# Transformer trunk with attention, dense FFN, mLSTM and top-2 expert mixture

A Trainium2 kernel in raw Bass, and a series of changes to it. Each change is traced through the code, then its result is given.

The kernel runs attention, a dense feed-forward layer, an mLSTM layer and a mixture of eight experts over 256 tokens. The sync engine streams weight chunks into six raw slots; the scalar engine writes a high half and the vector engine a low half into three split slots, and the tensor engine multiplies both. Each expert segment takes 42 chunks in seven blocks of 512 hidden units; up to three overflow segments follow the eight main ones. Per block the scalar engine writes `g_act`, the vector engine forms `h_row`, and the tensor engine transposes it and accumulates the down product. Counting semaphores such as `used`, `hi_made`, `lo_made`, `e_silu`, `e_h`, `comb_mm` and `comb_add` order the engines.

## The inputs

The reference program's inputs, by name, type and shape:

~~~text
x: float32 [1, 256, 1024]
mix_norm_even: float32 [1, 1024]
w_in_attn: float32 [1, 1024, 3072]
rel_bias: float32 [1, 8, 513]
w_out_attn: float32 [1, 1024, 1024]
ffn_norm_even: float32 [1, 1024]
w_dense_gate: float32 [1, 1024, 2816]
w_dense_up: float32 [1, 1024, 2816]
w_dense_down: float32 [1, 2816, 1024]
mix_norm_odd: float32 [1, 1024]
w_in_mlstm: float32 [1, 1024, 3080]
conv_w: float32 [1, 4, 1024]
conv_b: float32 [1, 1024]
b_igate: float32 [1, 4]
b_fgate: float32 [1, 4]
mh_norm_g: float32 [1, 1024]
w_out_mlstm: float32 [1, 1024, 1024]
ffn_norm_odd: float32 [1, 1024]
w_router: float32 [1, 1024, 8]
w_exp_gate: float32 [1, 8, 1024, 3584]
w_exp_up: float32 [1, 8, 1024, 3584]
w_exp_down: float32 [1, 8, 3584, 1024]
final_norm_g: float32 [1024]
~~~

## The kernel

This version passes the check below. Parts that the changes do not touch are left out, as marked.

~~~python
from contextlib import ExitStack
import concourse.bass as bass
from concourse import mybir
ALU = mybir.AluOpType
ACT = mybir.ActivationFunctionType
AX = mybir.AxisListType
F32 = mybir.dt.float32
F32R = mybir.dt.float32r
BF16 = mybir.dt.bfloat16
I32 = mybir.dt.int32
U32 = mybir.dt.uint32
P = 128
T = 256
TT = T // P
D = 1024
KT = D // P
HD = 64
NPAIR = 4
CHUNK = 64
FF = 2816
FB = 256
NFB = FF // FB
MLH = 4
MLV = 256
REL = 256
NE = 8
FE = 3584
EB = 512
NEB = FE // EB
EPS = 1e-6
NEG = -1e30
CAP = 15.0
FAR = 1000.0
W = 2048
NRAW = 6
NSPL = 3
C_OUT = 12
C_FFN = C_OUT + 4
C_MLIN = C_FFN + 3 * NFB
C_MLOUT = C_MLIN + 12
C_EXP = C_MLOUT + 4
PER_EXP = 6 * NEB
assert PER_EXP % NRAW == 0 and NRAW % NSPL == 0
V_MIXE, V_FFNE, V_MIXO, V_FFNO, V_MH, V_CB, V_CW = 0, 8, 16, 24, 32, 40, 48
NVEC = 80
def raw_slot(c):
    return c % NRAW
def split_slot(c):
    return c % NSPL
def expert_base(e):
    return e * PER_EXP
def trunk(nc, x, mix_norm_even, w_in_attn, rel_bias, w_out_attn, ffn_norm_even, w_dense_gate,
# ... lines 53 to 55 left out
    with ExitStack() as ctx:
        def sb(name, shape, dt=F32):
            return ctx.enter_context(nc.sbuf_tensor(name, shape, dt))
        def sem(name):
            return ctx.enter_context(nc.semaphore(name))
# ... lines 61 to 136 left out
        ps = ctx.enter_context(nc.psum_tensor("ps", [P, 8, 512], F32))
# ... lines 138 to 173 left out
        pick_ok, gathered, pickw_ok, pickw_tr, spread_ok = (sem(n) for n in (
            "pick_ok", "gathered", "pickw_ok", "pickw_tr", "spread_ok"))
        e_silu, e_h, e_tr, e_hi, e_lo, y_out, comb_mm, comb_add = (sem(n) for n in (
            "e_silu", "e_h", "e_tr", "e_hi", "e_lo", "y_out", "comb_mm", "comb_add"))
        fin_ok = sem("fin_ok")
        block = ctx.enter_context(nc.Block())
        G_EXP = 20
        def up_pos(n):
            return C_FFN + 1 if n == 0 else C_FFN + 3 * n
        def down_pos(n):
            return C_FFN + 4 + 3 * n if n < NFB - 1 else C_MLIN - 1
        def chunk_no(r, e=0, it=0):
            return C_EXP + r + e * PER_EXP + it * 6
        def raw_round(r, e=0, it=0):
            c = C_EXP + r
            return (c // NRAW + 1) * 16 + e * (PER_EXP // NRAW * 16) + it * 16
        FIRST = 4
        LAST = PER_EXP - 2
        @block.sync
        def _(sp):
            def load(c, src, shape):
                if c >= NRAW:
                    sp.wait_ge(lo_made, c - NRAW + 1)
                dst = raw[:, raw_slot(c), :].rearrange("p (a n) -> p a n", a=shape)
                sp.dma_start(dst, src).then_inc(raw_full[raw_slot(c)], 16)
            def rows(w, k0, k1, c0, c1):
                return w.rearrange("o (k p) n -> p (o k) n", p=P)[:, k0:k1, c0:c1]
# ... lines 201 to 248 left out
            def expert_loads(seg, expert):
                def one(r, kind, a, j, it):
                    sp.wait_ge(lo_made, chunk_no(r, seg, it) - (NRAW - 1))
                    if kind == "d":
                        src = w_exp_down.rearrange("o e (j k p) d -> p (o e) j k d", p=P, k=4)
# ... lines 254 to 264 left out
                for r, (kind, a) in enumerate([("g", 0), ("g", 1), ("u", 0), ("u", 1)]):
                    one(r, kind, a, 0, 0)
                with sp.Fori(0, NEB - 1) as it:
                    for k, (kind, a) in enumerate([("g", 0), ("g", 1), ("u", 0), ("u", 1)]):
                        one(FIRST + k, kind, a, it + 1, it)
                    for a in range(2):
                        one(FIRST + 4 + a, "d", a, it, it)
                for a in range(2):
                    one(LAST + a, "d", a, NEB - 1, 0)
            with sp.Fori(0, NE) as e:
                expert_loads(e, e)
# ... lines 276 to 287 left out
        def _(pool):
            n = [0]
            def done(ins):
                n[0] += 1
                ins.then_inc(pool_step, 1)
                pool.wait_ge(pool_step, n[0])
# ... lines 294 to 310 left out
                                    base=0, pattern=[[-1, P]], channel_multiplier=1))
            done(pool.affine_select(out=before[:, :], in_=before[:, :], compare_op=ALU.is_gt, fill=0.0,
                                    base=0, pattern=[[1, P]], channel_multiplier=-1))
            done(pool.affine_select(out=causal[:, :], in_=causal[:, :], compare_op=ALU.is_ge, fill=NEG,
                                    base=0, pattern=[[1, P]], channel_multiplier=-1))
            done(pool.affine_select(out=head_sel[:, :, :], in_=head_sel[:, :, :], compare_op=ALU.not_equal,
                                    fill=1.0, base=0, pattern=[[-1, MLH], [0, P]], channel_multiplier=1))
            pool.iota(slot_no[:, :], pattern=[[1, P]], base=0, channel_multiplier=0,
                      allow_small_or_imprecise_dtypes=True).then_inc(consts, 1)
            pool.dma_start(gate_w[:, :, :], w_in_mlstm.rearrange("o (k p) n -> p (o k) n", p=P)[:, :, 3072:3080]).then_inc(small_in, 16)
            pool.dma_start(router_w[:, :, :], w_router.rearrange("o (k p) n -> p (o k) n", p=P)).then_inc(small_in, 16)
            pool.dma_start(gate_b[:, 0:4], bass.AP(tensor=b_igate.tensor, offset=0, ap=[[0, P], [1, 4]])).then_inc(small_in, 16)
            pool.dma_start(gate_b[:, 4:8], bass.AP(tensor=b_fgate.tensor, offset=0, ap=[[0, P], [1, 4]])).then_inc(small_in, 16)
            pool.wait_ge(bias_in, 32)
            done(pool.memset(bias_t[0:CHUNK, :, 0:CHUNK], NEG))
            pool.memset(bias_t[0:CHUNK, :, P:P + CHUNK], NEG).then_inc(bias_ok, 1)
            def diag(buf, s):
                for a in range(2):
                    v = buf[:, s, a, :]
                    for q in (0, T):
                        ins = pool.affine_select(out=v[:, q:q + P], in_=v[:, q:q + P], compare_op=ALU.is_gt,
                                                 fill=0.0, base=0, pattern=[[1, P]], channel_multiplier=-1)
                return ins
            for i in range(0, 2 * NPAIR + 2):
                if i < 2 * NPAIR and i % 2 == 0:
                    pool.wait_ge(sp_ok, i // 2 + 1)
                    diag(work, i // 2 % 2).then_inc(spm_ok, 1)
                if 1 <= i < 2 * NPAIR and (i - 1) % 2 == 0:
                    pool.wait_ge(wexp_ok, (i - 1) // 2 + 1)
                    diag(work2, 0).then_inc(w_ok, 1)
            pool.wait_ge(h_ok, 12)
            pool.dma_start(final_g, bass.AP(tensor=final_norm_g.tensor, offset=0,
                                            ap=[[0, P], [1, D]])).then_inc(final_in, 16)
        @block.scalar
        def _(act):
            cursor = [0]
            steps = [0]
            def hi(c):
                act.wait_ge(raw_full[raw_slot(c)], 16 * (c // NRAW + 1))
                if c >= NSPL:
                    act.wait_ge(used, c - NSPL + 1)
                act.activation(w_hi[:, split_slot(c), :], raw[:, raw_slot(c), :], ACT.Copy).then_inc(hi_made, 1)
            def hi_upto(n):
                while cursor[0] < n:
                    hi(cursor[0])
                    cursor[0] += 1
            def hi_loop(c, it, stride_chunks=6):
                act.wait_ge(raw_full[raw_slot(c)], it * 16 + 16 * (c // NRAW + 1))
                act.wait_ge(used, it * 6 + (c - NSPL + 1))
                act.activation(w_hi[:, split_slot(c), :], raw[:, raw_slot(c), :], ACT.Copy).then_inc(hi_made, 1)
            def link(ins):
                steps[0] += 1
                ins.then_inc(act_step, 1)
                act.wait_ge(act_step, steps[0])
            def norm(n):
                for i in range(TT):
                    act.activation(junk[:, i, :], h[:, i, :], ACT.Square,
                                   accum_out=sumsq[:, n, i:i + 1]).then_inc(squared, 1)
                act.wait_ge(squared, TT * (n + 1))
                act.activation(root[:, n, :], sumsq[:, n, :], ACT.Sqrt, bias=eps_c[:, 0:1],
                               scale=1.0 / D).then_inc(rooted, 1)
            def gained_hi(g, dst):
                act.wait_ge(gain_ok, g + 1)
                act.activation(dst, gained[:, g % 2, :].rearrange("p (k t) -> p k t", t=P), ACT.Copy).then_inc(ghi_ok, 1)
            def norm_hi(g0):
                for i in range(TT):
                    for b in range(2):
                        gained_hi(g0 + 2 * i + b, xt_hi[:, 4 * b:4 * b + 4, i * P:(i + 1) * P])
# ... lines 379 to 385 left out
            for b in range(6):
                hi_upto(min(2 * b + 4, C_OUT))
                if b in (0, 3):
                    act.wait_ge(used, 2 * b + 2)
                    act.activation(qk[:, (0, 0, 0, 8)[b]:(0, 0, 0, 8)[b] + 4, :], ps[:, 4 * (b % 2):4 * (b % 2) + 4, 0:T],
                                   ACT.Copy, scale=HD ** -0.5).then_inc(q_out, 1)
            hi_upto(C_OUT + 3)
            for i in range(2 * NPAIR + 2):
                if i < 2 * NPAIR:
                    u, z = i // 2, 2 * (i % 2)
                    if i % 2 == 0:
# ... lines 397 to 402 left out
                    else:
# ... lines 404 to 410 left out
                        ins.then_inc(pexp_ok, 1)
                if 1 <= i <= 2 * NPAIR and (i - 1) % 2 == 0:
                    j = i - 1
                    act.wait_ge(b_done, j + 1)
# ... lines 415 to 426 left out
            def d_silu_step(n_par):
                act.activation(dense_s[:, :, :], ps[:, 0:2, 0:T], ACT.Silu).then_inc(d_silu, 1)
            def d_step(n, it=0, up=True, down=True, nxt=True):
                if up:
                    hi_loop(C_FFN + 2 + 3 * n + 1, it)
                act.wait_ge(used, it * 6 + up_pos(n) + 1)
                if n:
                    act.wait_ge(d_h, it * 2 + n)
                act.activation(dense_s[:, :, :], ps[:, 0:2, 0:T], ACT.Silu).then_inc(d_silu, 1)
                act.wait_ge(d_h, it * 2 + n + 1)
                if n >= 2:
                    act.wait_ge(used, it * 6 + down_pos(n - 2) + 1)
                act.activation(ffn_hi[:, n % 2, :, :], dense_h[:, :, :], ACT.Copy).then_inc(d_hi, 1)
                if down:
# ... lines 441 to 456 left out
            for b in range(6):
                hi_upto(min(C_MLIN + 2 * b + 4, C_MLOUT))
                if b < 2:
                    act.wait_ge(used, C_MLIN + 2 * b + 2)
                    act.activation(padded[:, 4 * b:4 * b + 4, 3:259], ps[:, 4 * (b % 2):4 * (b % 2) + 4, 0:T],
                                   ACT.Copy).then_inc(mevac_a, 1)
                elif b >= 4:
                    act.wait_ge(used, C_MLIN + 2 * b + 2)
                    act.activation(osig[:, :, 512 * (b - 4):512 * (b - 4) + 512], ps[:, 4 * (b % 2):4 * (b % 2) + 2, :],
                                   ACT.Sigmoid).then_inc(osig_ok, 1)
# ... lines 467 to 469 left out
            for k in range(8):
                act.wait_ge(conv_ok, k + 1)
                act.activation(conv_o[:, k, :], conv_o[:, k, :], ACT.Silu, bias=vec_t[:, V_CB + k:V_CB + k + 1]).then_inc(qk_ok, 1)
            act.wait_ge(gate_a, 1)
            act.activation(gates[:, :, 4:8], gates[:, :, 4:8], ACT.Exp, scale=-CAP).then_inc(gate_a, 1)
# ... lines 475 to 477 left out
            act.activation(rows_x[:, :], rows_x[:, :], ACT.Exp).then_inc(gate_a, 1)
            for g in range(MLH):
                b = 2 * (g % 2) + 1
                act.wait_ge(s_mm, g + 1)
                act.wait_ge(gate_d, 5)
                if g >= 2:
                    act.wait_ge(pt2_ok, g - 1)
                act.activation(work2[:, g % 2, 0, 0:T], ps[:, b, 0:T], ACT.Exp, bias=cols_a[:, 0, 0, g:g + 1])
                act.activation(work2[:, g % 2, 0, T:384], ps[:, b, T:384], ACT.Exp,
                               bias=cols_a[:, 0, 1, g:g + 1]).then_inc(e_ok, 1)
            for g in range(MLH):
                act.wait_ge(hrow_ok, 2 * g + 2)
                for i in range(TT):
                    act.activation(qk[:, 2 * g + i, :], xn[:, i, g * MLV:(g + 1) * MLV], ACT.Square,
                                   accum_out=head_ss[:, 2 * g + i:2 * g + i + 1]).then_inc(hss_ok, 1)
            act.wait_ge(hss_ok, 8)
            act.activation(head_root[:, :], head_ss[:, :], ACT.Sqrt, bias=eps_c[:, 0:1], scale=1.0 / MLV).then_inc(hroot_ok, 1)
            norm_hi(12)
            hi_upto(C_EXP)
            hi_upto(C_EXP + 3)
            act.wait_ge(h_ok, 12)
            norm(3)
            norm_hi(16)
            act.wait_ge(r_d, 1)
            for i in range(TT):
                ins = act.activation(pair_e[:, i:i + 1], top8[:, i, 1:2], ACT.Exp, bias=ntop[:, i:i + 1])
            ins.then_inc(r_a, 1)
            act.activation(head_ss[:, 0:1], head_ss[:, 0:1], ACT.Silu)
            def seg_hi(r, seg, it=0):
                c = C_EXP + r
                act.wait_ge(raw_full[raw_slot(c)], raw_round(r, seg, it))
                act.wait_ge(used, chunk_no(r, seg, it) - (NSPL - 1))
                act.activation(w_hi[:, split_slot(c), :], raw[:, raw_slot(c), :], ACT.Copy).then_inc(hi_made, 1)
            def seg_hidden_hi(blk):
                act.wait_ge(e_tr, blk + 1)
                act.activation(exp_hi, ps[:, 2, :].rearrange("p (m t) -> p m t", m=4), ACT.Copy).then_inc(e_hi, 1)
            def seg_gather_hi(g):
                for b in range(2):
                    act.wait_ge(gain_ok, g + (b + 1))
                    act.activation(slots_hi[:, 4 * b:4 * b + 4, :], gained[:, b, :].rearrange("p (k t) -> p k t", t=P),
                                   ACT.Copy).then_inc(ghi_ok, 1)
            def segment(seg, main):
                seg_hi(3, seg)
                act.wait_ge(pickw_tr, seg + 1)
                act.activation(spread[:, :, :], ps[:, 7, 0:T].rearrange("p (i t) -> p i t", i=TT), ACT.Copy).then_inc(spread_ok, 1)
                act.wait_ge(used, chunk_no(FIRST, seg))
                act.wait_ge(e_h, seg * NEB + 1)
                act.activation(g_act, ps[:, 0, :], ACT.Silu).then_inc(e_silu, 1)
                with act.Fori(0, NEB - 1) as it:
                    blk = seg * NEB + it
                    for k in range(4):
                        seg_hi(FIRST + k, seg, it)
                    seg_hidden_hi(blk)
                    seg_hi(FIRST + 4, seg, it)
                    seg_hi(FIRST + 5, seg, it)
                    act.wait_ge(used, chunk_no(FIRST + 4, seg, it))
                    act.wait_ge(e_h, blk + 2)
                    act.activation(g_act, ps[:, 0, :], ACT.Silu).then_inc(e_silu, 1)
                seg_hi(LAST, seg)
                seg_hi(LAST + 1, seg)
                seg_hidden_hi(seg * NEB + (NEB - 1))
                if main:
                    with act.If(seg < NE - 1):
                        seg_hi(PER_EXP, seg)
                    seg_gather_hi(seg * 2 + (G_EXP + 2))
                    with act.If(seg < NE - 1):
                        seg_hi(PER_EXP + 1, seg)
                act.wait_ge(used, chunk_no(PER_EXP, seg))
                act.activation(y_seg.rearrange("p (a n) -> p a n", a=2), ps[:, 3:5, :], ACT.Copy).then_inc(y_out, 1)
                if main:
                    with act.If(seg < NE - 1):
                        seg_hi(PER_EXP + 2, seg)
            seg_gather_hi(G_EXP)
            with act.Fori(0, NE) as e:
                segment(e, True)
            act.wait_ge(table_ok, 1)
            n_over = act.value_load(over_i[0:1, 3:4], min_val=0, max_val=3)
            with act.Fori(0, 3) as j:
                with act.If(n_over > j):
                    seg_gather_hi(j * 2 + (G_EXP + 2 * (NE + 1)))
                    for r in range(3):
                        seg_hi(r, j + NE)
                    segment(j + NE, False)
            act.wait_ge(h_ok, 13)
            norm(4)
        @block.vector
        def _(dve):
            cursor = [0]
            steps = [0]
            def lo_at(c):
                dve.tensor_tensor(w_lo[:, split_slot(c), :], raw[:, raw_slot(c), :],
                                  w_hi[:, split_slot(c), :].bitcast(F32), ALU.subtract).then_inc(lo_made, 1)
            def lo_upto(n):
                while cursor[0] < n:
                    dve.wait_ge(hi_made, cursor[0] + 1)
                    lo_at(cursor[0])
                    cursor[0] += 1
            def lo_loop(c, it):
                dve.wait_ge(hi_made, it * 6 + (c + 1))
                lo_at(c)
            def link(ins):
                steps[0] += 1
                ins.then_inc(dve_step, 1)
                dve.wait_ge(dve_step, steps[0])
            def norm(n):
                dve.wait_ge(rooted, n + 1)
                link(dve.reciprocal(rstd[:, n, :], root[:, n, :]))
                for i in range(TT):
                    dve.tensor_scalar(xn[:, i, :], h[:, i, :], rstd[:, n, i:i + 1], None, ALU.mult).then_inc(xn_ok, 1)
            def gain(g, v, b, bank):
                out = gained[:, g % 2, :].rearrange("p (k t) -> p k t", t=P)
                dve.wait_ge(turned, g + 1)
                dve.tensor_tensor(out, ps[:, bank, :].rearrange("p (k t) -> p k t", t=P),
                                  vec_t[:, v + 4 * b:v + 4 * b + 4].unsqueeze(2).to_broadcast([P, 4, P]),
                                  ALU.mult).then_inc(gain_ok, 1)
            def gained_lo(g, dst_lo, dst_hi):
                dve.wait_ge(ghi_ok, g + 1)
                dve.tensor_tensor(dst_lo, gained[:, g % 2, :].rearrange("p (k t) -> p k t", t=P),
                                  dst_hi.bitcast(F32), ALU.subtract).then_inc(glo_ok, 1)
            def norm_split(g0, v):
                def lo_of(q):
                    i, b = q // 2, q % 2
                    gained_lo(g0 + q, xt_lo[:, 4 * b:4 * b + 4, i * P:(i + 1) * P],
                              xt_hi[:, 4 * b:4 * b + 4, i * P:(i + 1) * P])
# ... lines 602 to 611 left out
            def add_h(src_bank, i, n, wait):
                dve.tensor_tensor(h[:, i, 512 * n:512 * n + 512], h[:, i, 512 * n:512 * n + 512],
                                  ps[:, src_bank, :], ALU.add).then_inc(h_ok, 1)
            dve.memset(share[:, :, 8:9], 0.0).then_inc(e_h, 1)
            dve.memset(pair_e[:, :], 0.0).then_inc(comb_add, 1)
            dve.wait_ge(vec_ok, 1)
            norm(0)
            lo_upto(3)
            norm_split(0, V_MIXE)
            for b in range(6):
                lo_upto(min(2 * b + 4, C_OUT))
                if b in (1, 4):
                    dve.wait_ge(used, 2 * b + 2)
                    d = 4 if b == 1 else 12
                    dve.tensor_copy(qk[:, d:d + 4, :], ps[:, 4 * (b % 2):4 * (b % 2) + 4, 0:T]).then_inc(kv_out, 1)
                if b in (2, 5):
                    dve.wait_ge(used, 2 * b + 2)
                    dve.tensor_copy(v_attn[:, b // 3, :, :], ps[:, 4 * (b % 2):4 * (b % 2) + 2, :]).then_inc(kv_out, 1)
            lo_upto(C_OUT + 3)
            for i in range(2 * NPAIR + 2):
                if i < 2 * NPAIR:
                    u, z = i // 2, 2 * (i % 2)
                    if i % 2 == 0:
# ... lines 635 to 639 left out
                    else:
# ... lines 641 to 659 left out
                        ins.then_inc(p_ok, 1)
                if 1 <= i <= 2 * NPAIR and (i - 1) % 2 == 1:
                    j = i - 1
                    dve.wait_ge(b_done, j + 1)
# ... lines 664 to 673 left out
            for n in range(2):
                for i in range(TT):
                    dve.wait_ge(used, C_OUT + 2 * n + 2)
                    add_h(2 * n + i, i, n, None)
            lo_upto(C_FFN + 3)
# ... lines 679 to 703 left out
            for q in range(4):
                dve.wait_ge(used, C_MLIN)
                add_h(4 + q, q // 2, q % 2, None)
            lo_upto(C_MLIN + 3)
# ... lines 708 to 717 left out
            for b in range(6):
                lo_upto(min(C_MLIN + 2 * b + 4, C_MLOUT))
                if b in (2, 3):
                    dve.wait_ge(used, C_MLIN + 2 * b + 2)
                    for i in range(TT):
                        ins = dve.tensor_copy(vrow[:, i, 2 * (b - 2):2 * (b - 2) + 2, 0:MLV],
# ... lines 724 to 781 left out
            for n in range(2):
                for i in range(TT):
                    dve.wait_ge(used, C_MLOUT + 2 * n + 2)
                    add_h(4 + 2 * n + i, i, n, None)
            lo_upto(C_EXP + 3)
# ... lines 787 to 821 left out
            def make_pick(table, e, dst=pick):
                for i in range(TT):
                    ins = dve.tensor_scalar(pick[:, i, :], slot_no[:, :], table[:, i, bass.ds(e, 1)], None, ALU.is_equal)
                ins.then_inc(pick_ok, 1)
            def make_pick_w(table, e):
                for i in range(TT):
                    ins = dve.tensor_scalar(pick_w[:, i, :], slot_no[:, :], table[:, i, bass.ds(e, 1)],
                                            share[:, i, bass.ds(e, 1)], ALU.is_equal, ALU.mult)
                ins.then_inc(pickw_ok, 1)
            def seg_lo(r, seg, it=0):
                dve.wait_ge(hi_made, chunk_no(r, seg, it) + 1)
                lo_at(C_EXP + r)
            def seg_gather(g, n):
                for b in range(2):
                    dve.wait_ge(gathered, n * 2 + (b + 1))
                    dve.tensor_tensor(gained[:, b, :].rearrange("p (k t) -> p k t", t=P),
                                      ps[:, 5 + b, :].rearrange("p (k t) -> p k t", t=P),
                                      vec_t[:, V_FFNO + 4 * b:V_FFNO + 4 * b + 4].unsqueeze(2).to_broadcast([P, 4, P]),
                                      ALU.mult).then_inc(gain_ok, 1)
                for b in range(2):
                    dve.wait_ge(ghi_ok, g + (b + 1))
                    dve.tensor_tensor(slots_lo[:, 4 * b:4 * b + 4, :], gained[:, b, :].rearrange("p (k t) -> p k t", t=P),
                                      slots_hi[:, 4 * b:4 * b + 4, :].bitcast(F32), ALU.subtract).then_inc(glo_ok, 1)
            def seg_hidden(blk):
                dve.wait_ge(e_silu, blk + 1)
                dve.tensor_tensor(h_row, g_act, ps[:, 1, :], ALU.mult).then_inc(e_h, 1)
            def seg_hidden_lo(blk):
                dve.wait_ge(e_hi, blk + 1)
                dve.tensor_tensor(exp_lo, ps[:, 2, :].rearrange("p (m t) -> p m t", m=4), exp_hi.bitcast(F32),
                                  ALU.subtract).then_inc(e_lo, 1)
            def segment(seg, main, expert, table):
                seg_lo(3, seg)
                make_pick_w(table, expert)
                if main:
                    make_pick(table, expert + 1)
                seg_hidden(seg * NEB)
                with dve.Fori(0, NEB - 1) as it:
                    blk = seg * NEB + it
                    for k in range(4):
                        seg_lo(FIRST + k, seg, it)
                    seg_hidden_lo(blk)
                    seg_lo(FIRST + 4, seg, it)
                    seg_lo(FIRST + 5, seg, it)
                    seg_hidden(blk + 1)
                seg_lo(LAST, seg)
                seg_lo(LAST + 1, seg)
                seg_hidden_lo(seg * NEB + (NEB - 1))
                if main:
                    with dve.If(seg < NE - 1):
                        seg_lo(PER_EXP, seg)
                    seg_gather(seg * 2 + (G_EXP + 2), seg + 1)
                    with dve.If(seg < NE - 1):
                        seg_lo(PER_EXP + 1, seg)
                        seg_lo(PER_EXP + 2, seg)
                dve.wait_ge(comb_add, seg * 4 + 1)
                for q, bank in enumerate((5, 6, 7, 2)):
                    i, n = q // 2, q % 2
                    dve.wait_ge(comb_mm, seg * 4 + (q + 1))
                    v = h[:, i, 512 * n:512 * n + 512]
                    dve.tensor_tensor(v, v, ps[:, bank, :], ALU.add).then_inc(comb_add, 1)
            dve.wait_ge(dve_step, steps[0])
            make_pick(slot_of, 0)
            seg_gather(G_EXP, 0)
            with dve.Fori(0, NE) as e:
                segment(e, True, e, slot_of)
            n_over = dve.value_load(over_i[0:1, 3:4], min_val=0, max_val=3)
            with dve.Fori(0, 3) as j:
                with dve.If(n_over > j):
                    expert = dve.value_load(over_i[0:1, bass.ds(j, 1)], min_val=0, max_val=NE - 1)
                    make_pick(slot_of2, expert)
                    seg_gather(j * 2 + (G_EXP + 2 * (NE + 1)), j + (NE + 1))
                    for r in range(3):
                        seg_lo(r, j + NE)
                    segment(j + NE, False, expert, slot_of2)
            dve.drain()
            dve.tensor_copy(share1[:, 0, 0:1], h[:, 0, 0:1]).then_inc(h_ok, 1)
            dve.wait_ge(final_in, 16)
            dve.wait_ge(rooted, 5)
            link(dve.reciprocal(rstd[:, 4, :], root[:, 4, :]))
            for i in range(TT):
                dve.scalar_tensor_tensor(out=xn[:, i, :], in0=h[:, i, :], scalar=rstd[:, 4, i:i + 1],
                                         in1=final_g, op0=ALU.mult, op1=ALU.mult).then_inc(fin_ok, 1)
        @block.tensor
        def _(pe):
            def x_still(out, hi_l, lo_l, wh, wl, start, stop):
                pe.matmul(out, hi_l, wl, start=start, stop=False, skip_group_check=True)
                pe.matmul(out, hi_l, wh, start=False, stop=False, skip_group_check=True)
                return pe.matmul(out, lo_l, wh, start=False, stop=stop, skip_group_check=True)
            def w_still(out, wh, wl, xh, xl, start, stop):
                pe.matmul(out, wl, xh, start=start, stop=False, skip_group_check=True)
                pe.matmul(out, wh, xl, start=False, stop=False, skip_group_check=True)
                return pe.matmul(out, wh, xh, start=False, stop=stop, skip_group_check=True)
            def halves(c, a):
                s = split_slot(c)
                return (w_hi[:, s, :].rearrange("p (a n) -> p a n", a=a), w_lo[:, s, :].rearrange("p (a n) -> p a n", a=a))
            def turn_rows(n_ready, sem_ready, banks=(0, 1, 2, 3)):
                for i in range(TT):
                    pe.wait_ge(sem_ready, n_ready + i + 1)
                    for k in range(KT):
                        ins = pe.transpose(ps[:, banks[2 * i + k // 4], (k % 4) * P:(k % 4 + 1) * P],
                                           xn[:, i, k * P:(k + 1) * P], ident[:, :])
                        if k % 4 == 3:
                            ins.then_inc(turned, 1)
# ... lines 925 to 928 left out
            def in_proj(c0, b, turned_form):
                base = 4 * (b % 2)
                for a in range(2):
                    pe.wait_ge(lo_made, c0 + a + 1)
                    wh, wl = halves(c0 + a, 4)
                    if turned_form:
                        for m in range(4):
                            for k in range(4):
                                ins = w_still(ps[:, base + m, 0:T], wh[:, k, m * P:(m + 1) * P], wl[:, k, m * P:(m + 1) * P],
                                              xt_hi[:, 4 * a + k, :], xt_lo[:, 4 * a + k, :],
                                              a == 0 and k == 0, a == 1 and k == 3)
                    else:
                        for i in range(TT):
                            for k in range(4):
                                ins = x_still(ps[:, base + i, :], xt_hi[:, 4 * a + k, i * P:(i + 1) * P],
                                              xt_lo[:, 4 * a + k, i * P:(i + 1) * P], wh[:, k, :], wl[:, k, :],
                                              a == 0 and k == 0, a == 1 and k == 3)
                    ins.then_inc(used, 1)
            def out_proj(c0, base):
                for n in range(2):
                    for a in range(2):
                        c = c0 + 2 * n + a
                        pe.wait_ge(lo_made, c + 1)
                        wh, wl = halves(c, 4)
                        for i in range(TT):
                            for k in range(4):
                                ins = x_still(ps[:, base + 2 * n + i, :], xt_hi[:, 4 * a + k, i * P:(i + 1) * P],
                                              xt_lo[:, 4 * a + k, i * P:(i + 1) * P], wh[:, k, :], wl[:, k, :],
                                              a == 0 and k == 0, a == 1 and k == 3)
                        ins.then_inc(used, 1)
            pe.wait_ge(glo_ok, 4)
            for b in range(6):
# ... lines 961 to 964 left out
            pe.wait_ge(kv_out, 4)
            for i in range(2 * NPAIR + 2):
                if i < 2 * NPAIR:
                    u, z = i // 2, 2 * (i % 2)
                    if i % 2 == 0:
# ... lines 970 to 984 left out
                    ins.then_inc(z_done, 1)
                if 1 <= i <= 2 * NPAIR:
                    j = i - 1
                    u, z = j // 2, 2 * (j % 2)
# ... lines 989 to 1002 left out
                if i >= 2:
# ... lines 1004 to 1015 left out
                    ins.then_inc(o_done, 1)
            pe.wait_ge(olo_ok, 2 * NPAIR)
            out_proj(C_OUT, 0)
            turn_rows(2, xn_ok)
            pe.wait_ge(glo_ok, 8)
            def d_up(n, it=0):
                if n:
                    pe.wait_ge(d_h, it * 2 + n)
                for q, c in enumerate((up_pos(n) - 1, up_pos(n))):
                    pe.wait_ge(lo_made, it * 6 + c + 1)
                    wh, wl = halves(c, KT)
                    for m in range(2):
                        for k in range(KT):
                            ins = w_still(ps[:, 2 * q + m, 0:T], wh[:, k, m * P:(m + 1) * P], wl[:, k, m * P:(m + 1) * P],
                                          xt_hi[:, k, :], xt_lo[:, k, :], k == 0, k == KT - 1)
                    ins.then_inc(used, 1)
            def d_down(n, it=0, first=False, last=False):
                c = down_pos(n)
                pe.wait_ge(lo_made, it * 6 + c + 1)
                pe.wait_ge(d_lo, it * 2 + n + 1)
                wh, wl = halves(c, 2)
                for i in range(TT):
                    for m in range(2):
                        for k in range(2):
                            ins = x_still(ps[:, 4 + 2 * i + m, :], ffn_hi[:, n % 2, k, i * P:(i + 1) * P],
                                          ffn_lo[:, n % 2, k, i * P:(i + 1) * P], wh[:, k, 512 * m:512 * m + 512],
                                          wl[:, k, 512 * m:512 * m + 512], first and k == 0, last and k == 1)
                ins.then_inc(used, 1)
            d_up(0)
            d_up(1)
# ... lines 1046 to 1056 left out
            def narrow(w, c0):
                for i in range(TT):
                    for k in range(KT):
                        for x, src in enumerate((xt_hi, xt_lo)):
                            ins = pe.matmul(ps[:, 7, c0 + 8 * i:c0 + 8 * i + 8], src[:, k, i * P:(i + 1) * P].bitcast(F32),
                                            w[:, k, :], start=(k == 0 and x == 0), stop=(k == KT - 1 and x == 1))
                return ins
            narrow(gate_w, 0).then_inc(gate_mm, 1)
# ... lines 1065 to 1121 left out
            def gather(n, seg):
                pe.wait_ge(pick_ok, n + 1)
                pe.wait_ge(comb_add, seg * 4 + 1)
                for k in range(KT):
                    for i in range(TT):
                        ins = pe.matmul(ps[:, 5 + k // 4, (k % 4) * P:(k % 4 + 1) * P], xn[:, i, k * P:(k + 1) * P],
                                        pick[:, i, :], start=(i == 0), stop=(i == 1))
                    if k % 4 == 3:
                        ins.then_inc(gathered, 1)
            def up(r, bank, a, seg, it=0):
                pe.wait_ge(lo_made, chunk_no(r, seg, it) + 1)
                wh, wl = halves(C_EXP + r, 4)
                for k in range(4):
                    ins = x_still(ps[:, bank, :], slots_hi[:, 4 * a + k, :], slots_lo[:, 4 * a + k, :],
                                  wh[:, k, :], wl[:, k, :], a == 0 and k == 0, a == 1 and k == 3)
                ins.then_inc(used, 1)
            def turn_hidden(blk):
                pe.wait_ge(e_h, blk + 2)
                for m in range(4):
                    ins = pe.transpose(ps[:, 2, m * P:(m + 1) * P], h_row[:, m * P:(m + 1) * P], ident[:, :])
                ins.then_inc(e_tr, 1)
            def down(r, a, blk, seg, it=0):
                pe.wait_ge(lo_made, chunk_no(r, seg, it) + 1)
                pe.wait_ge(e_lo, blk + 1)
                wh, wl = halves(C_EXP + r, 2)
                for k in range(2):
                    for m in range(2):
                        ins = x_still(ps[:, 3 + m, :], exp_hi[:, 2 * a + k, :], exp_lo[:, 2 * a + k, :],
                                      wh[:, k, 512 * m:512 * m + 512], wl[:, k, 512 * m:512 * m + 512], False, False)
                ins.then_inc(used, 1)
            def segment(seg, main, groups):
                pe.wait_ge(glo_ok, groups)
                pe.wait_ge(e_h, seg * NEB + 1)
                up(0, 0, 0, seg)
                up(1, 0, 1, seg)
                up(2, 1, 0, seg)
                up(3, 1, 1, seg)
                pe.wait_ge(pickw_ok, seg + 1)
                pe.wait_ge(comb_add, seg * 4 + 1)
                for i in range(TT):
                    ins = pe.transpose(ps[:, 7, i * P:(i + 1) * P], pick_w[:, i, :], ident[:, :])
                ins.then_inc(pickw_tr, 1)
                for m in range(2):
                    pe.matmul(ps[:, 3 + m, :], zero_b[:, 0:P], zero_b[:, :], start=True, stop=False, skip_group_check=True)
                with pe.Fori(0, NEB - 1) as it:
                    blk = seg * NEB + it
                    pe.wait_ge(e_h, blk + 2)
                    up(FIRST, 0, 0, seg, it)
                    up(FIRST + 1, 0, 1, seg, it)
                    turn_hidden(blk)
                    up(FIRST + 2, 1, 0, seg, it)
                    up(FIRST + 3, 1, 1, seg, it)
                    down(FIRST + 4, 0, blk, seg, it)
                    down(FIRST + 5, 1, blk, seg, it)
                turn_hidden(seg * NEB + (NEB - 1))
                if main:
                    gather(seg + 1, seg)
                for a in range(2):
                    down(LAST + a, a, seg * NEB + (NEB - 1), seg)
                pe.wait_ge(y_out, seg + 1)
                pe.wait_ge(spread_ok, seg + 1)
                if main:
                    pe.wait_ge(gain_ok, groups + 2)
                for q, bank in enumerate((5, 6, 7, 2)):
                    i, m = q // 2, q % 2
                    pe.matmul(ps[:, bank, :], spread[:, i, :], y_seg[:, 512 * m:512 * m + 512],
                              start=True, stop=True).then_inc(comb_mm, 1)
# ... lines 1189 to 1197 left out
_INS = ["x", "mix_norm_even", "w_in_attn", "rel_bias", "w_out_attn", "ffn_norm_even", "w_dense_gate",
# ... lines 1199 to 1201 left out
def kernel(**inputs):
# ... lines 1203 to 1208 left out
    for name in _INS:
        a = _np.ascontiguousarray(inputs[name])
        arrays[f"in_{name}_dram"] = a
        args.append(nc.dram_tensor(f"in_{name}_dram", a.shape, _mybir.dt.from_np(a.dtype), kind="ExternalInput").ap())
    args.append(nc.dram_tensor("out_dram", (1, T, D), F32, kind="ExternalOutput").ap())
# ... lines 1214 to 1217 left out
~~~

## The check

Each version is built for the chip and then run in the instruction-level simulator with its race detector on. The run must end, and the outputs must be finite and agree with the reference within bounds. A version can fail by a data race (a PSUM bank conflict among them), a semaphore race, a deadlock, NaN or inf, wrong values, a read of memory that it has not written, or a refusal by the build. The simulator fills memory that was never written with NaN and refuses most reads of bytes that still belong to an earlier tile.

## Change 1, to the kernel above

~~~diff
--- before.py
+++ after.py
@@ -520,19 +520,19 @@
                 seg_hi(3, seg)
                 act.wait_ge(pickw_tr, seg + 1)
                 act.activation(spread[:, :, :], ps[:, 7, 0:T].rearrange("p (i t) -> p i t", i=TT), ACT.Copy).then_inc(spread_ok, 1)
-                act.wait_ge(used, chunk_no(FIRST, seg))
-                act.wait_ge(e_h, seg * NEB + 1)
-                act.activation(g_act, ps[:, 0, :], ACT.Silu).then_inc(e_silu, 1)
                 with act.Fori(0, NEB - 1) as it:
                     blk = seg * NEB + it
+                    act.wait_ge(used, chunk_no(FIRST, seg, it))
+                    act.wait_ge(e_h, blk + 1)
+                    act.activation(g_act, ps[:, 0, :], ACT.Silu).then_inc(e_silu, 1)
                     for k in range(4):
                         seg_hi(FIRST + k, seg, it)
                     seg_hidden_hi(blk)
                     seg_hi(FIRST + 4, seg, it)
                     seg_hi(FIRST + 5, seg, it)
-                    act.wait_ge(used, chunk_no(FIRST + 4, seg, it))
-                    act.wait_ge(e_h, blk + 2)
-                    act.activation(g_act, ps[:, 0, :], ACT.Silu).then_inc(e_silu, 1)
+                act.wait_ge(used, chunk_no(LAST - 2, seg))
+                act.wait_ge(e_h, seg * NEB + NEB)
+                act.activation(g_act, ps[:, 0, :], ACT.Silu).then_inc(e_silu, 1)
                 seg_hi(LAST, seg)
                 seg_hi(LAST + 1, seg)
                 seg_hidden_hi(seg * NEB + (NEB - 1))
@@ -854,15 +854,15 @@
                 make_pick_w(table, expert)
                 if main:
                     make_pick(table, expert + 1)
-                seg_hidden(seg * NEB)
                 with dve.Fori(0, NEB - 1) as it:
                     blk = seg * NEB + it
+                    seg_hidden(blk)
                     for k in range(4):
                         seg_lo(FIRST + k, seg, it)
                     seg_hidden_lo(blk)
                     seg_lo(FIRST + 4, seg, it)
                     seg_lo(FIRST + 5, seg, it)
-                    seg_hidden(blk + 1)
+                seg_hidden(seg * NEB + (NEB - 1))
                 seg_lo(LAST, seg)
                 seg_lo(LAST + 1, seg)
                 seg_hidden_lo(seg * NEB + (NEB - 1))
~~~

The change moves the `g_act` activation in the scalar `segment` and the `seg_hidden` call in the vector `segment` to the head of the block loop, peeling the last block instead of the first. Two things are to be checked: whether the `used` counts awaited before each `ACT.Silu` are reached without needing that activation's own result, and whether `e_silu` and `e_h` still advance once per block in step.

In the loop the activation awaits `used` at `chunk_no(FIRST, seg, it)`, which is 69 + 42·seg + 6·it. At `it` = 0 this covers the four `up` calls ahead of the tensor loop. Later it also covers both `down` calls of the preceding iteration. Their low halves and `e_lo` come from `seg_lo` and `seg_hidden_lo` of that iteration, fed by `seg_hi` and `seg_hidden_hi` queued ahead of this activation. After the loop, `chunk_no(LAST - 2, seg)` is 103 + 42·seg, ending at the last `up` of the seventh block. No count needs the activation that awaits it.

`e_h` starts at 1 from the `share` memset. The activation of `blk` awaits `e_h` at `blk + 1` and raises `e_silu` to `blk + 1`; `seg_hidden(blk)` awaits that and raises `e_h` to `blk + 2`, the tensor loop's count. Hence `g_act` is free, and successive `h_row` writes are ordered through `e_silu`. The earlier `turn_hidden` read is ordered through `e_tr` and `e_hi`. Six passes and one tail give seven steps on both engines.

Verdict: it passes the check.

Result: the version passed the check.

## Change 2, on top of change 1

~~~diff
--- before.py
+++ after.py
@@ -502,7 +502,6 @@
             for i in range(TT):
                 ins = act.activation(pair_e[:, i:i + 1], top8[:, i, 1:2], ACT.Exp, bias=ntop[:, i:i + 1])
             ins.then_inc(r_a, 1)
-            act.activation(head_ss[:, 0:1], head_ss[:, 0:1], ACT.Silu)
             def seg_hi(r, seg, it=0):
                 c = C_EXP + r
                 act.wait_ge(raw_full[raw_slot(c)], raw_round(r, seg, it))
@@ -879,6 +878,7 @@
                     dve.wait_ge(comb_mm, seg * 4 + (q + 1))
                     v = h[:, i, 512 * n:512 * n + 512]
                     dve.tensor_tensor(v, v, ps[:, bank, :], ALU.add).then_inc(comb_add, 1)
+                dve.wait_ge(comb_add, seg * 4 + 5)
             dve.wait_ge(dve_step, steps[0])
             make_pick(slot_of, 0)
             seg_gather(G_EXP, 0)
@@ -893,7 +893,6 @@
                     for r in range(3):
                         seg_lo(r, j + NE)
                     segment(j + NE, False, expert, slot_of2)
-            dve.drain()
             dve.tensor_copy(share1[:, 0, 0:1], h[:, 0, 0:1]).then_inc(h_ok, 1)
             dve.wait_ge(final_in, 16)
             dve.wait_ge(rooted, 5)
~~~

The change removes the `ACT.Silu` on `head_ss[:, 0:1]`, adds a `comb_add` wait at the end of the vector `segment`, and removes `dve.drain()`. Two things are to be checked: whether `comb_add` at `seg * 4 + 5` means that all four adds into `h` of that segment are complete, and whether every access that `dve.drain()` ordered before the final `dve.tensor_copy` is ordered by another wait.

`comb_add` gets 1 from the `pair_e` memset and 4 from each segment's adds, and no other printed line raises it. It stands at 4·seg + 1 before a segment's adds and can reach `seg * 4 + 5` only with all four. The PSUM page of the Trainium skill states that an increment attached to an engine instruction fires on its completion, so the value means four finished adds. Overflow segments run for `j` below `n_over`, so their numbers continue from 8 without a gap.

After the removed `dve.drain()` the copy reads `h[:, 0, 0:1]`, a column of the slice that the add with `q` = 0 writes. The last executed segment ends in the new wait, at 33 when `n_over` is 0, and the copy stands behind it in the vector stream. The later `scalar_tensor_tensor` reads `h` behind the same wait, and `norm(4)` on the scalar engine reads it behind `h_ok` at 13, which the copy raises. `rstd` is ordered by `rooted` and `link`, and `final_g` by `final_in`. The copy's target `share1` appears in no other printed line. The removed activation carries no increment, and no later printed line reads `head_ss`.

Verdict: it passes the check.

Result: the version passed the check.

## Change 3, on top of change 1

~~~diff
--- before.py
+++ after.py
@@ -502,7 +502,6 @@
             for i in range(TT):
                 ins = act.activation(pair_e[:, i:i + 1], top8[:, i, 1:2], ACT.Exp, bias=ntop[:, i:i + 1])
             ins.then_inc(r_a, 1)
-            act.activation(head_ss[:, 0:1], head_ss[:, 0:1], ACT.Silu)
             def seg_hi(r, seg, it=0):
                 c = C_EXP + r
                 act.wait_ge(raw_full[raw_slot(c)], raw_round(r, seg, it))
@@ -873,7 +872,6 @@
                     with dve.If(seg < NE - 1):
                         seg_lo(PER_EXP + 1, seg)
                         seg_lo(PER_EXP + 2, seg)
-                dve.wait_ge(comb_add, seg * 4 + 1)
                 for q, bank in enumerate((5, 6, 7, 2)):
                     i, n = q // 2, q % 2
                     dve.wait_ge(comb_mm, seg * 4 + (q + 1))
~~~

The change removes the `ACT.Silu` on `head_ss[:, 0:1]` and the vector engine's wait on `comb_add` before the four adds into `h`. Two things are to be checked: whether the tensor engine's `comb_add` wait and the `comb_mm` increments order each add after the previous segment's write of the same `h` slice, and whether no later instruction needs the value that the activation left in `head_ss`.

The tensor `segment` executes `pe.wait_ge(comb_add, seg * 4 + 1)` before it transposes `pick_w`, outside any test of `main`. `comb_add` counts 1 for the memset and 4 for each earlier segment, so that value takes every earlier add. The four matmuls that raise `comb_mm` to `seg * 4 + 1` through `seg * 4 + 4` come later in the same stream. The vector engine awaits `comb_mm` at `seg * 4 + (q + 1)` before each add. The path is thus earlier add, `comb_add`, tensor engine, `comb_mm`, new add, and the read and write of each `h` slice follow the previous write. Within a segment the four slices are disjoint.

For segment 0 the earlier writers are the `add_h` calls. The scalar engine awaits `h_ok` at 12 before the `ghi_ok` increments that `seg_gather` awaits on the vector engine. After the last segment `dve.drain()` still stands before the copy that reads `h`.

The printed lines use `head_ss` as the target of the `Square` sums and as input of the `Sqrt` into `head_root`, both earlier. The removed activation raised no semaphore, and no later printed line reads its value.

Verdict: it passes the check.

Result: the version passed the check.

## Change 4, on top of change 3

~~~diff
--- before.py
+++ after.py
@@ -872,6 +872,7 @@
                     with dve.If(seg < NE - 1):
                         seg_lo(PER_EXP + 1, seg)
                         seg_lo(PER_EXP + 2, seg)
+                dve.wait_ge(comb_add, seg * 4 + 1)
                 for q, bank in enumerate((5, 6, 7, 2)):
                     i, n = q // 2, q % 2
                     dve.wait_ge(comb_mm, seg * 4 + (q + 1))
~~~

The change puts a vector-engine wait for `comb_add` at `seg * 4 + 1` ahead of the four adds into `h` in `segment`. Two things are to be checked: whether `comb_add`, counting the increment from the `pair_e` memset, reaches that value in every main and overflow segment before the wait, and whether that value means the previous segment's adds into `h` are complete.

`comb_add` is raised once by the `pair_e` memset and once by each add. Main segments 0 to 7 await 1, 5, and so on to 29; overflow segments 8 to 10 await 33, 37 and 41. An overflow segment runs only when `n_over > j`, so the executed numbers have no gap. Every needed increment belongs to a vector instruction issued earlier, and the adds among them have already passed their own `comb_mm` waits. The tensor engine also awaits the same value before its block loop, and the vector engine's `seg_hidden_lo` inside its loop depends on that loop through `e_tr` and `e_hi`. By the time the new wait is reached, the count is there.

None of the current segment's adds stands before the wait, so 4·seg + 1 consists of the memset and four adds from each earlier segment, all finished. The adds into `h` then find the previous writes complete. The tensor engine's path through `comb_add` and `comb_mm` still gives the same order for each slice. Inside a segment the four adds touch separate slices, and `dve.drain()` stays before the final read of `h`.

Verdict: it passes the check.

Result: the version passed the check.

## Change 5, on top of change 1

~~~diff
--- before.py
+++ after.py
@@ -502,7 +502,6 @@
             for i in range(TT):
                 ins = act.activation(pair_e[:, i:i + 1], top8[:, i, 1:2], ACT.Exp, bias=ntop[:, i:i + 1])
             ins.then_inc(r_a, 1)
-            act.activation(head_ss[:, 0:1], head_ss[:, 0:1], ACT.Silu)
             def seg_hi(r, seg, it=0):
                 c = C_EXP + r
                 act.wait_ge(raw_full[raw_slot(c)], raw_round(r, seg, it))
@@ -854,9 +853,9 @@
                 make_pick_w(table, expert)
                 if main:
                     make_pick(table, expert + 1)
+                seg_hidden(seg * NEB)
                 with dve.Fori(0, NEB - 1) as it:
                     blk = seg * NEB + it
-                    seg_hidden(blk)
                     for k in range(4):
                         seg_lo(FIRST + k, seg, it)
                     seg_hidden_lo(blk)
~~~

The change removes the `ACT.Silu` on `head_ss[:, 0:1]` and moves the vector engine's `seg_hidden` call at the head of the block loop to before the loop, for the segment's first block. Two things are to be checked: whether no later instruction needs the value that the activation left in `head_ss`, and whether `e_h` advances once per block as the scalar and tensor engines' waits require.

The last printed use of `head_ss` besides the removed line is the `Sqrt` into `head_root`, which comes earlier. The removed activation raises no semaphore, so this part changes nothing that follows.

`e_h` is 1 from the `share` memset and 2 after `seg_hidden(seg * NEB)` in segment 0. The only other call stands after the loop, so the vector loop adds nothing. The tensor engine's pass 0 awaits 2, consumes through chunk 74 and leaves `used` at 75. Its pass 1 awaits `e_h` at 3.

The scalar engine's head of pass 1 needs `used` at 75 and `e_h` at 2, so its activation runs. Its next `seg_hi` calls take chunks 75 to 78 and need `used` at 73, 74, 75 and 76. Three pass, leaving `hi_made` at 78; the fourth stops. The vector engine's `seg_lo` for chunk 78 needs `hi_made` at 79. The vector engine waits for the scalar engine, the scalar engine for `used` from the tensor engine, and the tensor engine for an `e_h` increment behind the vector loop. None can move.

Verdict: it deadlocks.

Result: the version deadlocked.

~~~text
DeadlockException: Deadlock detected!
simulate(): machine quiescent with 8 timeline(s) still parked — deadlock:
  Core 0: DVE waits for ACT, ACT waits for PE, PE waits for DVE.
  The program has branches, so an instruction said to be still to come may never run.
  Core 0: DVE is stuck at I-2119 (TensorTensor, kernel.py:567): hi_made (Sem106) is 78 and must be >= 79. ACT I-1030 (Activation, kernel.py:509) adds 1 on each pass of its loop, and ACT is stuck in that loop at I-1094; 23 more instructions would add to it.
  Core 0: ACT is stuck at I-1094 (Activation, kernel.py:509): used (Sem108) is 75 and must be >= 76. PE I-4587 (Matmult, kernel.py:908) adds 1 on each pass of its loop, and PE is stuck in that loop at I-5285; 23 more instructions would add to it.
[cut]
~~~
